# A change to a kernel

A Trainium2 kernel in raw Bass. Each change is traced through the code before it is run; then its result is given, and at the end why.

## The inputs

From the reference program:

~~~python
D_MODEL = 1024
BATCH = 1
SEQ = 256
DEPTH = 1
CHUNK = 64
N_MEM = 256
SB_HEADS = 8
SB_HEAD_DIM = 64
SB_WIDTH = SB_HEADS * SB_HEAD_DIM
SB_BLOCK = 128
CONV_CH = 256
CONV_WIDTH = 31
SSM_CH = 256
SSM_GROUP = 16
SSM_GROUPS = SSM_CH // SSM_GROUP
SSM_STATE = 64
MIX_WIDTH = SB_WIDTH + CONV_CH + SSM_CH
IN_PROJ = 3 * SB_WIDTH + 2 * CONV_CH + SSM_CH
XA_HEADS = 4
XA_HEAD_DIM = D_MODEL // XA_HEADS
XA_WIDTH = XA_HEADS * XA_HEAD_DIM
FFN_HIDDEN = ((int(math.ceil(8 * D_MODEL / 3)) + 255) // 256) * 256
EPS = 1e-6
DEPTH_2 = 2
GRID_W = 64
QBLOCK = 128
NORM_EPS = 1e-6
ROPE_THETA = 10000.0
NEG_INF = -1e30
MLA_HEADS = 8
MLA_Q_RANK = 384
MLA_KV_RANK = 256
MLA_NOPE = 64
MLA_ROPE = 32
MLA_V = 64
DIL_PAIRS = ((128, 1), (512, 4), (2048, 16))
DIL_HALF = 64
DIL_SLOTS = 4
DIL_GROUPS = len(DIL_PAIRS)
DIL_HEADS = DIL_SLOTS * DIL_GROUPS
DIL_HEAD_DIM = 64
GQA_HEADS = 16
GQA_KV_HEADS = 4
GQA_HEAD_DIM = 64
FFN_HIDDEN_2 = -(-8 * D_MODEL // (3 * 256)) * 256
def setup_inputs(seed=0):
    out = dict(first_inputs(seed))
    for name, value in second_inputs(seed + 1).items():
        if name != "x":
            out[name + "_2"] = value
    return out
def setup_inputs(seed=0):
    import zlib
    import numpy as np
    out = dict(_drawn_inputs(seed))
    spreads = {}
    factors = {'norm_mix_g': 2.799,
     'sb_q_norm_g': 8.0,
     'sb_k_norm_g': 8.0,
     'conv_ln_g': 5.487,
     'conv_ln_b': 5.408,
     'ssm_lam_re': 8.0,
     'branch_norm_g': 3.388,
     'norm_xa_g': 8.0,
     'norm_mem_g': 8.0,
     'xa_q_norm_g': 8.0,
     'xa_k_norm_g': 8.0,
     'norm_ffn_g': 4.391,
     'mix_norm_ab_2': 8.0,
     'mla_q_norm_2': 8.0,
     'mla_kv_norm_2': 8.0,
     'mix_norm_c_2': 8.0,
     'gqa_q_norm_2': 8.0,
     'gqa_k_norm_2': 8.0,
     'ffn_norm_2': 3.854,
     'final_norm_2': 2.837}
    for name, (base, spread) in spreads.items():
        noise = np.random.default_rng([zlib.crc32(name.encode()), seed]).standard_normal(out[name].shape)
        drawn = base * np.exp(spread * noise) if base else spread * noise
        out[name] = __import__('jax').numpy.asarray(drawn.astype(out[name].dtype))
    for name, factor in factors.items():
        out[name] = (out[name] * factor).astype(out[name].dtype)
    return out
~~~

## The kernel

This version passes the check below. Parts that the changes do not touch are left out, as marked.

~~~python
import math
from contextlib import ExitStack
import concourse.bass as bass
from concourse import mybir
F32 = mybir.dt.float32
F32R = mybir.dt.float32r
ALU = mybir.AluOpType
ACT = mybir.ActivationFunctionType
AX = mybir.AxisListType
P = 128
T = 256
TT = T // P
# ... lines 13 to 45 left out
        self.bank = {}
# ... lines 47 to 56 left out
    def tile(self, name, idx, engine, ends=None, bank=None):
        self.tile_no[name, idx] = self.tiles
        self.bank_no[name, idx] = len(self.ring)
        self.bank[name, idx] = len(self.ring) % 4 if bank is None else bank
# ... lines 61 to 95 left out
def make_plan():
# ... lines 97 to 151 left out
    p.piece(("gkv", 0))
    p.tile("gk", 0, "dve", None, 0)
    p.tile("gk", 1, "dve", ("gkv", 0), 1)
    for j, (b0, b1) in enumerate(((2, 3), (5, 6), (0, 1), (2, 3))):
        p.piece(("gq", j))
        p.tile("gq", 2 * j, "dve", None, b0)
        p.tile("gq", 2 * j + 1, "dve", ("gq", j), b1)
    p.piece(("gkv", 1))
    p.tile("gv", 0, "act", None, 5)
    p.tile("gv", 1, "act", ("gkv", 1), 6)
# ... lines 162 to 167 left out
def make_stats():
# ... lines 169 to 171 left out
    names += [("norm", 2, 0)]
    names += [("xq", h, 1) for h in range(4)]
    names += [("norm", 3, 0), ("norm", 4, 0), ("lat", 0, 2), ("lat", 1, 1), ("norm", 5, 0), ("norm", 6, 0)]
    names += [("g", j, 1) for j in G_ORDER]
    names += [("norm", 7, 0)]
# ... lines 177 to 229 left out
def build(nc, ins, out, consts, const_at, early_consts):
    plan = make_plan()
    stat_no, group_no = make_stats()
    pieces = plan.pieces
    ctx = ExitStack()
    with ctx:
# ... lines 236 to 239 left out
        bank = [ctx.enter_context(nc.psum_tensor(f"bank{i}", [P, 512], F32)) for i in range(8)]
# ... lines 241 to 249 left out
        ones = sb("ones", [P, P])
# ... lines 251 to 361 left out
        x_sum = sb("x_sum", [P, 512])
# ... lines 363 to 381 left out
        s_hf = sem("normed_ready"); s_hhi = sem("act_hi_ready"); s_h = sem("act_ready")
        s_res = sem("residual_ready")
        s_xsq = sem("x_squares_ready"); s_acc = sem("x_squares_added"); s_xss = sem("x_squares_summed")
        s_xhi = sem("x_hi_ready"); s_xlo = sem("x_lo_ready")
        s_colx = sem("x_rms_columns_out"); s_col = sem("x_rms_columns"); s_den = sem("mean_square_ready")
# ... lines 387 to 420 left out
        LOADS = {"gq": 4, "gqa_wo": 4}
# ... lines 422 to 476 left out
        def stat_release(n):
            name, idx = next(k for k, v in stat_no.items() if v == n)
            if name == "norm":
# ... lines 480 to 484 left out
            if name == "g":
                return ev["dve"], (plan.evac["gq", 2 * idx + 1] if idx < 4 else plan.evac["gk", 1])[1]
# ... lines 487 to 493 left out
        def _(sp):
# ... lines 495 to 503 left out
            PLAIN = {"wk": "xa_wk", "wv": "xa_wv", "w_out": "w_out", "wq": "xa_wq", "xa_wo": "xa_wo",
                     "gkv": "gqa_w_kv_2", "w_out_ab": "w_out_ab_2"}
            def load(name):
# ... lines 507 to 519 left out
                elif kind == "gq":
# ... lines 521 to 595 left out
                at_ = slice(512 * half, 512 * half + 512)
                sp.dma_start(by_token[:, 1, at_], y_tok[:, 1, at_]).then_inc(s_store, 16)
            sp.wait_ge(s_store, 48)
        @block.gpsimd
        def _(pool):
            pool.memset(ones[:], 1.0).then_inc(pool_step, 1)
            pool.memset(negones[:], -1.0).then_inc(pool_step, 1)
            pool.memset(eps[:], EPS).then_inc(pool_step, 1)
            pool.memset(conv_in, 0.0).then_inc(pool_step, 1)
            pool.wait_ge(s_landed[0], 16)
            pool.dma_start(m_tok, ins["mem"][0].rearrange("(t p) d -> p t d", p=P)).then_inc(s_mem, 16)
            for k, n in enumerate(("ssm_b_re", "ssm_b_im")):
                pool.dma_start(b_raw[:, k, :, :], ins[n][0].rearrange("(s g) q h -> (g q) s h", g=2)).then_inc(s_bc, 16)
            for k, n in enumerate(("ssm_c_re", "ssm_c_im")):
                pool.dma_start(c_raw[:, k, :, :], ins[n][0].rearrange("(a g) h q -> (g h) a q", a=2)).then_inc(s_bc, 16)
            pool.dma_start(pw2, ins["conv_pw2_w"][0].rearrange("(c p) n -> p c n", p=P)).then_inc(s_wsmall, 16)
            pool.dma_start(glu, ins["ssm_glu_w"][0].rearrange("(c p) n -> p c n", p=P)).then_inc(s_wsmall, 16)
            pool.wait_ge(s_toksq, 1)
            pool.wait_ge(s_tok[0], 1)
            pool.wait_ge(s_tr, TR_RAW + 4)
            pool.memset(b_nat, 0.0).then_inc(pool_step, 1)
            def add_squares(n):
                at_ = 4 * (n - 2)
                half = (x_sum[:, 0:T], x_sum[:, T:2 * T])
                pool.wait_ge(s_xsq, at_ + 2)
                if n > 2:
                    pool.wait_ge(s_xss, n - 2)
                pool.tensor_tensor(x_sum[:], hf[:, 0, :], hf[:, 1, :], ALU.add).then_inc(s_acc, 1)
                for j in range(2):
                    pool.wait_ge(s_xsq, at_ + 3 + j)
                    pool.wait_ge(s_acc, at_ + 1 + j)
                    pool.tensor_tensor(x_sum[:], x_sum[:], hf[:, j, :], ALU.add).then_inc(s_acc, 1)
                pool.wait_ge(s_acc, at_ + 3)
                pool.tensor_tensor(half[0], half[0], half[1], ALU.add).then_inc(s_acc, 1)
            add_squares(2)
            add_squares(3)
            pool.dma_start(late, consts[:, early_consts:]).then_inc(s_late, 16)
            for n in range(4, 8):
                add_squares(n)
            pool.dma_start(final_gain, ins["final_norm_2"].rearrange("(a n) -> a n", a=1).to_broadcast([P, D])).then_inc(s_gain, 16)
        @block.scalar
        def _(act):
            steps = [0]
            def step(instruction):
                steps[0] += 1
                instruction.then_inc(act_step, 1)
                act.wait_ge(act_step, steps[0])
            def split(g, h):
                landed, free = split_waits(g, h)
                if free is not None:
                    act.wait_ge(tile_done, free)
                act.wait_ge(s_landed[g % SLOTS], landed)
                n = half_words(g)
                act.activation(whi[g % SLOTS][:, h * n:h * n + n], raw[g % SLOTS][:, h * n:h * n + n], ACT.Copy)\
                   .then_inc(s_split_hi, 1)
            def after(name, idx):
                for g, h in plan.ends[name, idx]:
                    if g < len(pieces):
                        split(g, h)
            def tile_in(name, idx):
                act.wait_ge(tile_done, tile_value(name, idx))
                return ring_bank(name, idx)
            def evacuate(name, idx, dst, scale=1.0, rows=P, cols=T, first=0, follow=True):
                b = tile_in(name, idx)
                act.activation(dst, b[first:rows, 0:cols], ACT.Copy, scale=scale).then_inc(ev["act"], 1)
                if follow:
                    after(name, idx)
            def squares(stat, number, src, width):
                n = SQ[stat] + number
                if n >= 2:
                    act.wait_ge(s_ss, n - 1)
                act.activation(sq[:, n % 2, 0:width], src, ACT.Square).then_inc(s_sq, 1)
            def x_high(n, m):
                g_ = NORM_GAIN[n] + m
                act.wait_ge(s_res, XT[n] + m + 1)
                act.activation(mem_hi[:, m, :], xT[:, m, :], ACT.Copy, scale=col[:, g_:g_ + 1]).then_inc(s_xhi, 1)
            def x_rms_of(n):
                k, ss = stat_no["norm", n], bank[5 if n == 6 else 4][:, 0:T]
                act.wait_ge(s_xss, n - 1)
                act.wait_ge(*stat_release(k - 2))
                r = rms[:, k % 2, 0:T]
                if n in (2, 4, 6):
                    act.activation(x_eps[:], ss, ACT.Copy, scale=EPS / D, bias=EPS * EPS)
                act.activation(r, ss, ACT.Ln, scale=1.0 / D, bias=eps[:, 0:1]).then_inc(s_rms, 1)
                act.wait_ge(s_rms, 2 * k + 1)
                act.activation(x_rms[:], r, ACT.Exp, scale=-0.5).then_inc(s_rms, 1)
            def x_rms_columns(n):
                k = 1 if n == 4 else 2
                act.wait_ge(s_col, k)
                act.activation(x_rms_col[:], bank[3 + 2 * k][:, 0:4].rearrange("p (t k) -> p t k", t=2), ACT.Copy).then_inc(s_colx, 1)
                act.wait_ge(s_colx, k)
            def rms_from(stat, width=T):
                n = stat_no[stat]
                act.wait_ge(s_den, DEN[stat] + 1)
                r = rms[:, n % 2, 0:width]
                act.activation(r, r, ACT.Ln).then_inc(s_rms, 1)
                act.wait_ge(s_rms, 2 * n + 1)
                act.activation(r, r, ACT.Exp, scale=-0.5).then_inc(s_rms, 1)
            def rms_of(stat, src, count, width=T):
                n = stat_no[stat]
                groups = {"branch": 3 if stat[1] == 0 else 1, "lat": 2 if stat[1] == 0 else 1}.get(stat[0], 1)
                act.wait_ge(s_ss, SQ[stat] + groups)
                if n >= 2:
                    release = stat_release(n - 2)
                    act.wait_ge(*release)
                r = rms[:, n % 2, 0:width]
                act.activation(r, src, ACT.Ln, scale=1.0 / count, bias=eps[:, 0:1]).then_inc(s_rms, 1)
                act.wait_ge(s_rms, 2 * n + 1)
                act.activation(r, r, ACT.Exp, scale=-0.5).then_inc(s_rms, 1)
            def token_scale(which, tok, landed):
                for t in range(TT):
                    act.wait_ge(*landed[t])
                    act.activation((rms, v_sb)[t].rearrange("p a n -> p (a n)"), tok[:, t, :], ACT.Square,
                                   accum_out=tok_sums[:, which, t:t + 1]).then_inc(s_toksq, 1)
                act.wait_ge(s_toksq, 2 * which + 2)
                act.activation(tok_scale[:, which, :], tok_sums[:, which, :], ACT.Ln, scale=1.0 / D, bias=eps[:, 0:1])\
                   .then_inc(s_tokln, 1)
                act.wait_ge(s_tokln, which + 1)
                act.activation(tok_scale[:, which, :], tok_scale[:, which, :], ACT.Exp, scale=-0.5).then_inc(s_tokr, 1)
                act.wait_ge(s_tokr, which + 1)
            def normed_high(which, c):
                hi, gain = (act_hi, mem_hi)[which], (mix_gain, col[:, ROW["norm_mem_g"]:ROW["norm_mem_g"] + KC])[which]
                act.wait_ge(s_tr, (TR_X, TR_MEM)[which] + c + 1)
                act.activation(hi[:, c, :], bank[4 + c % 4][:, (c // 4) * T:(c // 4) * T + T], ACT.Copy,
                               scale=gain[:, c:c + 1]).then_inc(s_nhi, 1)
            act.dma_start(rows[0:KC, :], ins["norm_mix_g"].rearrange("a n -> (a n)").rearrange("(r p) -> r p", p=P)).then_inc(s_mix, 16)
            act.dma_start(cst[:, 0:P], consts[:, 0:P]).then_inc(s_ident, 16)
            act.dma_start(cst[:, P:], consts[:, P:early_consts]).then_inc(s_cst, 16)
            act.dma_start(tap_rows[0:62, :], ins["conv_dw_w"][0].rearrange("j (c p) -> (j c) p", p=P)).then_inc(s_rows, 16)
            act.dma_start(log_dt[:], ins["ssm_log_dt"][0:1, :].to_broadcast([P, 16])).then_inc(s_rows, 16)
            act.preload_act_table_set(LN_EXP_TABLES)
            act.wait_ge(pool_step, 4)
            act.wait_ge(s_tr, 1)
            act.activation(mix_gain[:], bank[4][:, 0:KC], ACT.Copy).then_inc(s_trev, 1)
            token_scale(0, x_tok, [(s_x[t], 16) for t in range(TT)])
            act.activation(sq.rearrange("p a n -> p (a n)"), x_tok[:, 1, :], ACT.Copy, scale=tok_scale[:, 0, 1:2])\
               .then_inc(s_tok[1], 1)
            act.wait_ge(s_trev, 1)
            for h in range(2):
                split(0, h)
                for c in range(4 * h, 4 * h + 4):
                    normed_high(0, c)
            for g in range(1, SLOTS):
                split(g, 0)
                split(g, 1)
            def sigmoid(x, dst):
                step(act.activation(dst, x, ACT.Exp, scale=-1.0))
                step(act.activation(dst, dst, ACT.Ln, bias=1.0))
                return act.activation(dst, dst, ACT.Exp, scale=-1.0)
            def coef(k):
                return ssm_col[:, k, :]
            dt_, lrdt, angle, mag, sin_, half_sin = (coef(k) for k in range(6))
            token_scale(1, m_tok, [(s_mem, 16)] * TT)
            act.activation(m_tok[:, 1, :], m_tok[:, 1, :], ACT.Copy, scale=tok_scale[:, 1, 1:2]).then_inc(s_tok[1], 1)
            for i in range(2):
                evacuate("u", i, u[:, i, :])
# ... lines 752 to 1075 left out
            x_rms_columns(4)
# ... lines 1077 to 1115 left out
            ffn_tail(1, 6, lambda: pair_squares("gk", "g", 0, 4, split_last=False))
            x_rms_of(6)
            rms_from(("g", 4), 512)
            after("gk", 1)
            x_rms_columns(6)
            for i in range(1, 5):
                if i > 1:
                    rms_from(("g", G_ORDER[i - 1]), 512)
                pair_squares("gq", "g", 2 * i - 2, G_ORDER[i], split_last=i < 4)
            def gv_out(t):
                evacuate("gv", t, gv[:, t, :], scale=x_rms_col[:, t, 0:1], follow=False)
            def attend_pairs(first, pairs):
                for i in range(pairs + 3):
                    if i == 1:
                        rms_from(("g", G_ORDER[4]), 512)
                        gv_out(0)
                        after("gq", 7)
# ... lines 1133 to 1175 left out
        def _(dve):
# ... lines 1177 to 1196 left out
            def rms_wait(stat):
                dve.wait_ge(s_rms, 2 * stat_no[stat] + 2)
# ... lines 1199 to 1265 left out
            def qk_norm(j):
                rms_wait(("qk", j))
                for k, n in enumerate("qk"):
                    gain = qscale[:, 0:1] if k == 0 else col[:, ROW["sb_k_norm_g"]:ROW["sb_k_norm_g"] + 1]
                    scaled(qkn[:, j, k, :], ring_bank(n, j)[:, 0:T], gain, stat_no["qk", j], k * T)\
# ... lines 1271 to 1386 left out
            def conv_norm():
                rms_wait(("ln", 0))
                for c in range(2):
                    g_ = ROW["conv_ln_g"] + c
                    last = scaled(conv_s[:, c, :], conv_y[:, c, :], col[:, g_:g_ + 1], stat_no["ln", 0])
# ... lines 1392 to 1404 left out
            def branch_scaled(k):
# ... lines 1406 to 1412 left out
                for c in range(2):
                    g_ = ROW["branch_norm_g"] + at_ + c
                    last = scaled(hf[:, k % 2, c * T:c * T + T], src[:, c, :], col[:, g_:g_ + 1], stat_no[stat])
# ... lines 1416 to 1422 left out
            for h in range(4):
# ... lines 1424 to 1430 left out
                for k in range(2):
                    g_ = ROW["xa_k_norm_g"] + k
                    scaled(xkn[:, 2 * h + k, :], ring_bank("xk", 2 * h + k)[:, 0:T], col[:, g_:g_ + 1],
                           stat_no["xk", h]).then_inc(ev["dve"], 1)
# ... lines 1435 to 1479 left out
            def mean_square(stat, src, count, k=1):
                n = stat_no[stat]
# ... lines 1482 to 1489 left out
            def xq_scaled(h):
                rms_wait(("xq", h))
                for k in range(2):
                    scaled(xqn[:, 2 * h + k, :], ring_bank("xq", 2 * h + k)[:, 0:T], qscale[:, 1 + k:2 + k],
                           stat_no["xq", h]).then_inc(ev["dve"], 1)
# ... lines 1495 to 1530 left out
            def feed_forward(f, n):
# ... lines 1532 to 1547 left out
                def chunk(i, first=False, last=False):
# ... lines 1549 to 1551 left out
                    if first:
                        dve.wait_ge(s_rms, 2 * stat_no["norm", n - 1] + 2)
# ... lines 1554 to 1606 left out
            def lat_norm(k):
# ... lines 1608 to 1611 left out
                for c in range(a, b):
                    g_ = ROW["mla_q_norm_2"] + c
                    last = scaled(hf[:, k % 2, (c - a) * T:(c - a) * T + T], lat[:, c, :], col[:, g_:g_ + 1], stat_no[stat])
# ... lines 1615 to 1692 left out
            def g_scaled(i):
                j = G_ORDER[i]
                name = "gq" if j < 4 else "gk"
# ... lines 1696 to 1698 left out
                for k in range(2):
                    scaled(gqn[:, j, k, :], ring_bank(name, n0 + k)[:, 0:T], gain, stat_no["g", j], k * T)\
# ... lines 1701 to 1705 left out
            after("gk", 1)
            for i in range(1, 4):
                g_mean(i)
                after("gq", 2 * i - 1)
                g_scaled(i)
                g_rotate(i - 1)
            def attend_pairs(first, pairs):
# ... lines 1713 to 1719 left out
                for i in range(pairs + 4):
# ... lines 1721 to 1745 left out
                    if i == pairs:
                        after("gq", 7)
# ... lines 1748 to 1759 left out
        def _(pe):
# ... lines 1761 to 1763 left out
                return pe.matmul(dst, w[1], a[0], start=False, stop=stop, **kw)
            def claim(name, idx, piece):
                g = plan.piece_no[piece]
                pe.wait_ge(s_split_lo, max(split_value(g, 0), split_value(g, 1)))
                for tile in reversed(plan.ring[:plan.bank_no[name, idx]]):
                    if plan.bank[tile] == plan.bank[name, idx]:
                        evac_wait(pe, *tile)
                        break
                return ring_bank(name, idx)
            def project(name, idx, piece, c0, act=None, rows=P, cols=P, h_first=None, x_first=None, needs=(), hooks={}):
                b = claim(name, idx, piece)
                kc, _ = piece_shape(piece)
                hi, lo = weights(piece)
                a_hi, a_lo = act or (act_hi, act_lo)
                for k in range(kc):
                    if h_first is not None and k % 2 == 0:
                        pe.wait_ge(s_h, h_first + k // 2 + 1)
                    if x_first is not None:
                        pe.wait_ge(s_xlo, XT[x_first] + k + 1)
                    if k in hooks:
                        hooks[k]()
                    for tile, value in needs:
                        if tile == k:
                            pe.wait_ge(s_olo, value)
                    last = three(b[0:cols, 0:T], (hi[:, k, c0:c0 + cols], lo[:, k, c0:c0 + cols]),
                                 (a_hi[:, k, :], a_lo[:, k, :]), k == 0, k == kc - 1)
                last.then_inc(tile_done, 1)
            def project_abreast(n, tiles):
                views = []
                for name, idx, piece, c0 in tiles:
                    b = claim(name, idx, piece)
                    hi, lo = weights(piece)
                    views.append((b[:, 0:T], hi[:, :, c0:c0 + P], lo[:, :, c0:c0 + P]))
                for k in range(KC):
                    pe.wait_ge(s_xlo, XT[n] + k + 1)
                    for b, hi, lo in views:
                        last = three(b, (hi[:, k, :], lo[:, k, :]), (mem_hi[:, k, :], mem_lo[:, k, :]), k == 0, k == KC - 1)
                        if k == KC - 1:
                            last.then_inc(tile_done, 1)
            def x_rms_columns(n):
                pe.wait_ge(s_rms, 2 * stat_no["norm", n] + 2)
                for t in range(TT):
                    last = plain(bank[5 if n == 4 else 7][:, 2 * t:2 * t + 2], x_rms[0:1, t * P:t * P + P], ones[0:1, 0:2], t == 0, t == 1)
                last.then_inc(s_col, 1)
            def project_tokens(name, idx, piece, t, act=None, h_first=None, hooks={}):
                b = claim(name, idx, piece)
                kc, n = piece_shape(piece)
                hi, lo = weights(piece)
                a_hi, a_lo = act or (act_hi, act_lo)
                for k in range(kc):
                    at_ = slice(t * P, t * P + P)
                    if k in hooks:
                        hooks[k]()
                    pe.matmul(b[:, 0:n], a_hi[:, k, at_], hi[:, k, :], start=k == 0, stop=False)
                    pe.matmul(b[:, 0:n], a_hi[:, k, at_], lo[:, k, :], start=False, stop=False)
                    last = pe.matmul(b[:, 0:n], a_lo[:, k, at_], hi[:, k, :], start=False, stop=k == kc - 1)
                last.then_inc(tile_done, 1)
            def plain(dst, w, a, start=True, stop=True):
                return pe.matmul(dst, w, a, start=start, stop=stop, skip_group_check=True)
            def sum_squares(stat, number, dst, tiles, first, last, matrix=None, claimed=False):
                n = SQ[stat] + number
                pe.wait_ge(s_sq, n + 1)
                k = stat_no[stat]
                if first and number == 0 and k and not claimed:
                    pe.wait_ge(s_rms, 2 * k - 1)
                if matrix is not None:
                    ins_ = plain(dst, matrix, sq[:, n % 2, 0:512], first, last)
                else:
                    for i in range(tiles):
                        ins_ = plain(dst, ones[:], sq[:, n % 2, i * T:i * T + T], first and i == 0, last and i == tiles - 1)
                ins_.then_inc(s_ss, 1)
            def norm_sums(n, number, dst=None):
                sum_squares(("norm", n), number, dst if dst is not None else bank[4][:, 0:T], 2,
                            number == 0, number == 3)
            def norm_sum(n):
                pe.wait_ge(s_acc, 4 * (n - 2) + 4)
                pe.wait_ge(s_rms, 2 * stat_no["norm", n] - 1)
                plain(bank[5 if n == 6 else 4][:, 0:T], ones[:], x_sum[:, 0:T]).then_inc(s_xss, 1)
            def keep_clock(count, b=7):
                for _ in range(count):
                    plain(bank[b][:, 0:P], ones[:], ones[:])
            def token_transposes(tok, which, tiles):
                for t in range(TT):
                    pe.wait_ge(s_tok[t], which + 1)
                for c in tiles:
                    if c >= 4:
                        pe.wait_ge(s_nlo, KC * which + c - 3)
                    for t in range(TT):
                        last = pe.transpose(bank[4 + c % 4][:, (c // 4) * T + t * P:(c // 4) * T + t * P + P],
                                            tok[t][:, c * P:c * P + P], ident)
                    last.then_inc(s_tr, 1)
            pe.wait_ge(s_ident, 16)
            pe.wait_ge(s_mix, 16)
            pe.transpose(bank[4][:, 0:KC], rows[0:KC, :], ident[0:KC, 0:KC]).then_inc(s_tr, 1)
            for t in range(TT):
                pe.wait_ge(s_x[t], 16)
                for c in range(KC):
                    last = pe.transpose(bank[c // 2][:, (c % 2) * T + t * P:(c % 2) * T + t * P + P],
                                        x_tok[:, t, c * P:c * P + P], ident)
                    if t == TT - 1 and c % 2:
                        last.then_inc(s_tr, 1)
            pe.wait_ge(s_trev, 1)
            x_scaled = [x.rearrange("p a n -> p (a n)") for x in (hf, sq)]
            token_transposes(x_scaled, 0, range(4))
            pe.wait_ge(pool_step, 4)
            pe.wait_ge(s_raw, 2)
            for c in range(KC):
                if c % 4 == 0:
                    pe.wait_ge(s_split_lo, split_value(0, c // 4))
                pe.wait_ge(s_nlo, c + 1)
                w = [x[:, c, :] for x in weights(("w_in", "u", 0))]
                for i in range(2):
                    last = three(ring_bank("u", i)[:, 0:T], [x[:, P * i:P * i + P] for x in w],
                                 (act_hi[:, c, :], act_lo[:, c, :]), c == 0, c == KC - 1)
                    if c == KC - 1:
                        last.then_inc(tile_done, 1)
                if c < 4:
                    token_transposes(x_scaled, 0, (c + 4,))
            pe.wait_ge(s_raw, 4)
            pe.wait_ge(s_cst, 16)
            pe.wait_ge(s_rows, 16 * ROW_DMAS)
            pe.transpose(bank[3][:, 0:ROWS], rows[0:ROWS, :], ident[0:ROWS, 0:ROWS])
            pe.transpose(bank[3][:, T:T + 62], tap_rows[0:62, :], ident[0:62, 0:62]).then_inc(s_tr, 1)
            for n in ("cb", "ca"):
                for i in range(2):
                    if (n, i) == ("cb", 1):
                        pe.wait_ge(s_trev, 3)
                    project(n, i, ("w_in", n, 0), P * i)
                token_transposes([m_tok[:, t, :] for t in range(TT)], 1, range(4) if n == "cb" else range(4, KC))
            def ssm_matrices():
                pe.wait_ge(s_bc_nat, 1)
                for k in range(2):
                    for a in range(2):
                        pe.transpose(bank[5][:, (2 * k + a) * P:(2 * k + a) * P + P],
                                     b_nat[:, k, 4 * a:4 * a + 4, :].rearrange("p s c -> p (s c)"), ident)
                        last = pe.transpose(bank[6][:, (2 * k + a) * P:(2 * k + a) * P + P],
                                            c_nat[:, k, a, :, :].rearrange("p g q -> p (g q)"), ident)
                last.then_inc(s_bcT, 1)
            def inputs_of(s):
                a, r = s // 4, slice(32 * (s % 4), 32 * (s % 4) + 32)
                if s == 0:
                    pe.wait_ge(s_bc_ev, 2)
                    evac_wait(pe, "u", 1)
                if s == 1:
                    pe.wait_ge(s_cvp, 1)
                b = bank[bu_bank(s)]
                if s >= 3:
                    pe.wait_ge(s_bu_ev, s)
                for k in range(2):
                    last = plain(b[:, k * T:k * T + T], bT[r, k, a, :], u[r, a, :], k == 0, k == 1)
                last.then_inc(s_bu, 1)
            def outputs_of(q):
                pe.wait_ge(s_state, q + 1)
                if q:
                    pe.wait_ge(s_sbev, (q + 1) // 2)
                if q == 2:
                    pe.wait_ge(s_y, 1)
                for i, (part, pr) in enumerate(((0, 1), (0, 3), (1, 0), (1, 2))):
                    for k in range(2):
                        s = 2 * q + k
                        r = slice(32 * (s % 4), 32 * (s % 4) + 32)
                        last = plain(bank[7][r, T:2 * T], cT[:, part, s, :], prod[pr][:, k, :], i == 0, i == 3)
                last.then_inc(s_yq, 1)
            def conv_taps(c):
# ... lines 1928 to 1930 left out
                for j in range(TAPS):
                    s = j % 2
                    b = conv_banks[s][:, c * T:c * T + T]
                    for i in range(4):
                        r, to = slice(32 * i, 32 * i + 32), 32 * ((i + s) % 4)
                        last = plain(b[to:to + 32, :], conv_diag[r, c, j, :], conv_in[r, c, j:j + T], c == 0 and j < 2, c == 1 and j >= TAPS - 2)
                last.then_inc(s_cv, 1)
            def conv_sum():
                pe.wait_ge(s_cvp, 1)
                plain(conv_banks[0][:], ident2[:, 32:32 + P], conv_part, False, True).then_inc(s_cvs, 1)
# ... lines 1941 to 1958 left out
            def scores_of(h):
# ... lines 1960 to 1967 left out
                plain(b[:, 0:T], k[:, 0:P], q, True, False)
                plain(b[:, T:T + P], k[:, P:T], q[:, P:T], False, False)
                plain(b[:, 0:P], ident, seen, False, False)
                plain(b[:, T:T + P], ident, seen, False, True).then_inc(s_z, 1)
            def sums_of(h):
                b, l = bank[5 + h % 2], zt[:, h % 2, :]
                pe.wait_ge(s_l, h + 1)
                plain(b[:, 0:T], negtri, l[:, 0:T], False, False)
                plain(b[:, P:T], negones[:], l[:, T:T + P], False, False)
                plain(b[:, T:T + P], negtri, l[:, T:T + P], False, True).then_inc(s_incl, 1)
            def values_of(h):
# ... lines 1979 to 1988 left out
                plain(bank[7][r, 0:T], v_sb[:, 0, 64 * h:64 * h + 64], w[:, 0:T], True, False)
                plain(bank[7][r, P:T], v_sb[:, 1, 64 * h:64 * h + 64], w[:, T:T + P], False, True).then_inc(s_sbo, 1)
# ... lines 1991 to 1995 left out
            def gated(m0):
                for m in range(m0, m0 + 2):
                    for k in range(2):
                        last = plain(bank[4][:, (m - m0) * T:(m - m0) * T + T], glu[:, k, m * P:m * P + P], ssm_y[:, k, :],
                                     k == 0, k == 1)
                last.then_inc(s_glu, 1)
            def side_work(h, slot):
                if (h, slot) == (4, SLOT_A):
                    pe.wait_ge(s_cvy, 1)
                    pe.wait_ge(s_rms, 2 * stat_no["xk", 3] + 1)
                    for c in range(2):
                        last = plain(bank[4][:, 0:T], ones[:], conv_y[:, c, :], c == 0, c == 1)
# ... lines 2008 to 2010 left out
                if (h, slot) == (5, SLOT_A):
                    pe.wait_ge(s_wsmall, 32)
                    pe.wait_ge(s_rms, 2 * stat_no["ln", 0] + 1)
                    gated(2)
                if (h, slot) == (5, SLOT_B):
                    pe.wait_ge(s_conv, CONV_OUT)
                    pe.wait_ge(s_ssm_act, 1)
                    for m in range(2):
                        for k in range(2):
                            last = plain(bank[4][:, m * T:m * T + T], pw2[:, k, m * P:m * P + P], conv_s[:, k, :],
# ... lines 2021 to 2033 left out
            for h in range(8):
# ... lines 2035 to 2046 left out
                if h < 3:
                    pe.wait_ge(s_rms, 2 * stat_no["xk", h] + 1)
# ... lines 2049 to 2076 left out
            for h in range(4):
                for k in range(2):
                    project("xq", 2 * h + k, ("wq", h), P * k, XN, x_first=2 if h == k == 0 else None)
                    if h == 0 and k == 1:
                        norm_sum(2)
# ... lines 2082 to 2111 left out
            def cross_scores(h, b):
# ... lines 2113 to 2115 left out
                for l in range(TT):
                    for k in range(2):
                        last = plain(b[:, l * T:l * T + T], xqn[:, 2 * h + k, l * P:l * P + P], xkn[:, 2 * h + k, :],
                                     k == 0, k == 1)
                return last
            def cross_values(h, b, pT):
                if h == 0:
                    evac_wait(pe, "xv", 7)
                for d in range(2):
                    for m in range(TT):
                        last = plain(b[:, d * T:d * T + T], xv[:, m, 256 * h + P * d:256 * h + P * d + P], pT[:, m, :],
# ... lines 2127 to 2132 left out
            def feed_forward(f, n, before):
# ... lines 2134 to 2136 left out
                def hidden(i, j, value, first=False):
# ... lines 2138 to 2143 left out
                    for g in range(2):
                        for k in range(KC):
# ... lines 2146 to 2152 left out
                            if first and j == 0 and g == 1 and k == 3:
                                norm_sum(n)
# ... lines 2155 to 2168 left out
                def output_tokens(j, value, hidden_value, end=False):
# ... lines 2170 to 2172 left out
                    for t in range(TT):
                        for half in range(2):
                            b, of, to = bank[4 + 2 * t + half], slice(t * P, t * P + P), slice(512 * half, 512 * half + 512)
                            plain(b[:], hid_hi[:, j, of], w[0][:, to], False, False)
                            plain(b[:], hid_hi[:, j, of], w[1][:, to], False, False)
                            last = plain(b[:], hid_lo[:, j, of], w[0][:, to], False, end)
# ... lines 2179 to 2182 left out
                def x_by_tokens():
                    pe.wait_ge(s_rms, 2 * stat_no["norm", n] + 1)
                    for c in range(KC):
                        for t in range(TT):
                            at_ = slice((c % 4) * P, (c % 4) * P + P)
                            plain(bank[4 + 2 * t + c // 4][:, at_], xT[:, c, t * P:t * P + P], ident, c % 4 == 0, False)
# ... lines 2189 to 2224 left out
            project_abreast(4, [("lat", i, ("ab", "lat", i // 2), P * (i % 2)) for i in range(4)])
            norm_sum(4)
# ... lines 2227 to 2230 left out
            for n in ("dq", "dk"):
                for i in range(6):
# ... lines 2233 to 2235 left out
                    if (n, i) == ("dq", 1):
                        x_rms_columns(4)
            for i in range(6):
                project_tokens("dv", i, ("ab", "dv", i // 2), i % 2, XN)
            def swapped(n, x, rw, k):
# ... lines 2241 to 2246 left out
                plain(dst, m, x).then_inc(s_rot, 1)
# ... lines 2248 to 2257 left out
                    mla_swapped((3, 6).index(h))
            for h in range(8):
                project("mk", h, ("ukv", 0), P * h, (act_hi[:, 3:5, :], act_lo[:, 3:5, :]))
                if h in (1, 5):
                    mla_swapped(2 + (1, 5).index(h))
            def mla_scores(h, b):
                pe.wait_ge(s_rd, h // 2 + 2)
                if h == 0:
                    pe.wait_ge(s_rq, 1)
                if h < 2:
                    evac_wait(pe, "mk", 6 + h)
                if h == 3:
                    evac_wait(pe, "mv", 1)
                for l in range(TT):
                    last = plain(b[:, l * T:l * T + T], mqT[0:96, h, l * P:l * P + P], mkT[0:96, h, :])
                return last
            for h in range(2):
                mla_scores(h, score_bank(4 + h)).then_inc(s_score, 1)
            for t in range(TT):
                b = claim("mv", t, ("ukv", 0))
                ws = [w.rearrange("p c (h n) -> p c h n", h=8)[:, :, :, 64:128] for w in weights(("ukv", 0))]
                at_ = slice(t * P, t * P + P)
                for k in range(2):
                    for i, (a, w) in enumerate(((act_hi, ws[0]), (act_hi, ws[1]), (act_lo, ws[0]))):
                        last = pe.matmul(b[:].rearrange("p (h n) -> p h n", h=8), a[:, 3 + k, at_], w[:, k, :, :],
                                         start=k == 0 and i == 0, stop=k == 1 and i == 2)
                last.then_inc(tile_done, 1)
            def mla_values(h, b, pT):
                r = slice(64 * (h % 2), 64 * (h % 2) + 64)
                for m in range(TT):
                    last = plain(b[r, 0:T], mv[:, m, 64 * h:64 * h + 64], pT[:, m, :], m == 0, m == 1)
                return last
            def dil_scores(s):
                r = slice(64 * (s % 2), 64 * (s % 2) + 64)
                for g in range(3):
                    if s:
                        pe.wait_ge(s_dbias, 3 * s - 2 + g)
                    elif g == 2:
                        pe.wait_ge(s_exp, 11)
                    c = 2 * g + s // 2
                    for l in range(TT):
                        last = plain(bank[DIL_BANKS[g]][:, l * T:l * T + T], dq[r, c, l * P:l * P + P], dk[r, c, :])
                    last.then_inc(s_dscore, 1)
            attend(4, 8, mla_scores, mla_values, probs, probsT, lambda i: (4 + i // 2, i % 2 == 0), 2, 2,
                   lambda: dil_scores(0))
            for s in range(4):
                r = slice(64 * (s % 2), 64 * (s % 2) + 64)
                if s < 3:
                    dil_scores(s + 1)
                pe.wait_ge(s_dp, 2 * s + 2)
                for g in range(3):
                    n = 3 * s + g
                    if n >= 2:
                        pe.wait_ge(s_dpte, n - 1)
                    for l in range(TT):
                        for m in range(TT):
                            last = pe.transpose(bank[3 + n % 2][:, m * T + l * P:m * T + l * P + P],
                                                dprobs2[:, s % 2, l, g * T + m * P:g * T + m * P + P], ident)
                    last.then_inc(s_dpt, 1)
                if s == 0:
                    pe.wait_ge(s_olo, OHI[7])
                for g in range(3):
                    pe.wait_ge(s_dpte, 3 * s + g + 1)
                    for m in range(TT):
                        head = 4 * g + s
                        last = plain(bank[5 + s // 2][r, 0:T], dv[:, m, 64 * head:64 * head + 64], dprobsT[:, g, m, :],
                                     g == 0 and m == 0, g == 2 and m == 1)
                last.then_inc(s_do, 1)
            residual_projection("w_out_ab", 5, ((0, OHI["dil", 0]), (5, OHI["dil", 1])))
            feed_forward(1, 5, "w_out_ab")
            def g_swapped(i):
                j = G_ORDER[i]
                evac_wait(pe, *(("gq", 2 * j + 1) if j < 4 else ("gk", 1)))
                if i == 0:
                    pe.wait_ge(s_colx, 2)
# ... lines 2333 to 2344 stand in the diff
                    evac_wait(pe, "gq", 5 + 2 * tile)
                pe.wait_ge(s_rd, 5 + G_ORDER.index(tile // 2) + 1)
                for l in range(TT):
                    for half in range(2):
                        r = slice(64 * half, 64 * half + 64)
                        last = plain(b[half][:, l * T:l * T + T], gqn[r, tile // 2, tile % 2, l * P:l * P + P],
                                     gqn[r, 4, tile // 4, :])
                        if l == TT - 1:
                            last.then_inc(s_score, 1)
            def gqa_values(tile, b, pT):
                for m in range(TT):
                    for half in range(2):
                        kv = 2 * (tile // 4) + half
                        last = plain(b[64 * half:64 * half + 64, 0:T], gv[:, m, 64 * kv:64 * kv + 64], pT[half][:, m, :],
                                     m == 0, m == 1)
                        if m == TT - 1:
                            last.then_inc(s_o, 1)
            def attend_pairs(first, pairs):
                for i in range(1, pairs + 3):
                    if i < pairs:
                        a = first + 2 * i
                        if i >= 2:
                            pe.wait_ge(s_exp, a - 2)
                        gqa_scores(i, (score_bank(a), score_bank(a + 1)))
                    if 2 <= i < pairs + 2:
                        a = first + 2 * (i - 2)
                        if i == 2:
                            g_swapped(4)
                            evac_wait(pe, "gv", 1)
                        pe.wait_ge(s_p, a + 2)
                        for half in range(2):
                            if i >= 3:
                                pe.wait_ge(s_pte, a + half - 1)
                            for l in range(TT):
                                for m in range(TT):
                                    last = pe.transpose(bank[4 + half][:, m * T + l * P:m * T + l * P + P],
                                                        gprobs[:, (a + half) % 4, l, m * P:m * P + P], ident)
                            last.then_inc(s_pt, 1)
                    if i >= 3:
                        c = i - 3
                        a = first + 2 * c
                        pe.wait_ge(s_pte, a + 2)
                        if c == 1:
                            pe.wait_ge(s_turn, 1)
                        if c >= 2:
                            pe.wait_ge(s_olo, OHI[8 + c - 2])
                        gqa_values(c, bank[6 + c % 2], (gprobsT[:, a % 4, :, :], gprobsT[:, (a + 1) % 4, :, :]))
            gqa_scores(0, (score_bank(12), score_bank(13)))
            project_tokens("gv", 0, ("gkv", 1), 0, XN, hooks={4: lambda: g_sum(4)})
            project_tokens("gv", 1, ("gkv", 1), 1, XN, hooks={2: lambda: g_swapped(3)})
            attend_pairs(12, 8)
            residual_projection("gqa_wo", 7, ((0, OHI[14]), (7, OHI[15])))
            feed_forward(2, 7, "gqa_wo")
_INS = [
    "x", "mem", "norm_mix_g", "w_in", "sb_q_norm_g", "sb_k_norm_g", "conv_dw_w", "conv_dw_b", "conv_ln_g",
    "conv_ln_b", "conv_pw2_w", "ssm_lam_re", "ssm_lam_im", "ssm_log_dt", "ssm_b_re", "ssm_b_im", "ssm_c_re",
    "ssm_c_im", "ssm_d", "ssm_glu_w", "branch_norm_g", "w_out", "norm_xa_g", "norm_mem_g", "xa_wq", "xa_wk",
    "xa_wv", "xa_q_norm_g", "xa_k_norm_g", "xa_wo", "norm_ffn_g", "ffn_w_in", "ffn_w_out", "mix_norm_ab_2",
    "w_in_ab_2", "mla_q_norm_2", "mla_kv_norm_2", "mla_w_uq_2", "mla_w_ukv_2", "w_out_ab_2", "mix_norm_c_2",
    "gqa_w_q_2", "gqa_w_kv_2", "gqa_q_norm_2", "gqa_k_norm_2", "gqa_w_o_2", "ffn_norm_2", "ffn_w_in_2",
    "ffn_w_out_2", "final_norm_2",
]
def make_program(nc, shapes):
    table, const_at, early = constant_table()
    ins = {n: nc.dram_tensor(f"in_{n}_dram", shapes[n], F32, kind="ExternalInput").ap() for n in _INS}
    consts = nc.dram_tensor("consts_dram", table.shape, F32, kind="ExternalInput").ap()
    out = nc.dram_tensor("out_0_dram", (1, T, D), F32, kind="ExternalOutput").ap()
    build(nc, ins, out, consts, const_at, early)
    return table
def kernel(**inputs):
    import numpy as _np
    import concourse.bacc as _bacc
    from concourse.bass_utils import run_bass_kernel_spmd as _run
    nc = _bacc.Bacc("TRN2", target_bir_lowering=False, num_devices=1)
    arrays = {f"in_{n}_dram": _np.ascontiguousarray(inputs[n]) for n in _INS}
# ... lines 2420 to 2423 left out
~~~

## The check

Each version is built for the chip and then run in the instruction-level simulator with its race detector on. The run must end, and the outputs must be finite and agree with the reference within bounds. A version can fail by a data race, a semaphore race, a deadlock, NaN or inf, wrong values, a read of memory that it has not written, or a refusal by the build. The simulator fills memory that was never written with NaN and refuses most reads of bytes that still belong to an earlier tile.

## Change 1, to the kernel above

~~~diff
--- before.py
+++ after.py
@@ -2333,12 +2333,12 @@
                 swapped(5 + i, gqn[:, j, :, :].rearrange("p k t -> p (k t)"), P, 2)
             def g_sum(i):
                 sum_squares(("g", G_ORDER[i]), 0, bank[4][:], 2, True, True, blocks, claimed=i == 0)
-            project_abreast(6, [("gk", k, ("gkv", 0), P * k) for k in range(2)])
-            GQ_HOOKS = ({4: lambda: g_sum(0), 6: lambda: norm_sum(6)}, {4: lambda: x_rms_columns(6)},
-                        {4: lambda: g_sum(1)}, {4: lambda: g_swapped(0)},
-                        {4: lambda: g_sum(2)}, {4: lambda: g_swapped(1)},
-                        {4: lambda: g_sum(3)}, {4: lambda: g_swapped(2)})
-            for n in range(8):
+            project_abreast(6, [("gk", k, ("gkv", 0), P * k) for k in range(2)]
+                            + [("gq", k, ("gq", 0), P * k) for k in range(2)])
+            GQ_HOOKS = {2: {4: lambda: g_sum(0), 6: lambda: norm_sum(6)}, 3: {4: lambda: x_rms_columns(6)},
+                        4: {2: lambda: g_sum(1), 5: lambda: g_swapped(0)}, 5: {4: lambda: g_sum(2)},
+                        6: {2: lambda: g_swapped(1), 5: lambda: g_sum(3)}, 7: {4: lambda: g_swapped(2)}}
+            for n in range(2, 8):
                 project("gq", n, ("gq", n // 2), P * (n % 2), XN, hooks=GQ_HOOKS[n])
             def gqa_scores(tile, b):
                 if tile < 2:
~~~

### Trace

1. The diff, hunk by hunk.
   - `project_abreast(6, ...)` grows from two tiles to four: gk0, gk1, gq0, gq1. It touches pieces ("gkv",0) and ("gq",0), `s_split_lo`, `s_xlo`, `tile_done` and four PSUM banks.
   - `GQ_HOOKS` becomes a dict with keys 2 to 7. The hooks of old tiles 0 and 1 move to tiles 2 and 3: `g_sum(0)` (bank 4), `norm_sum(6)`, `x_rms_columns(6)` (bank 7). Later `g_sum` and `g_swapped` hooks shift too.
   - The loop becomes `range(2, 8)`.

2. Tile numbering. The plan registers gk0, gk1, gq0, gq1, then gq2 onward. In abreast the last trip k=7 increments `tile_done` in list order, then gq2 to gq7 follow. Eight gq tiles and two gk tiles are each counted once, and every `tile_value` keeps its meaning. `GQ_HOOKS[n]` has an entry for n=2..7. This closes.

3. Banks of the abreast group. The plan gives gk0=0, gk1=1 and, from `((2, 3), (5, 6), (0, 1), (2, 3))`, gq0=2, gq1=3. The four groups are in distinct banks, so one `first_mm` cannot clear another's bits. `claim` waits for the last ring tile of each bank. Whether the feed-forward tail uses banks 2 and 3 outside the ring lies in left-out lines. The operands `mem_hi`/`mem_lo` are guarded per chunk by `pe.wait_ge(s_xlo, XT[n] + k + 1)`.

4. Can the claim on piece ("gq",0) block? It needs that piece's split before the squares of gk. `split` is driven by ends of earlier pieces, `SLOTS` apart. `SLOTS` and the body of `ffn_tail` are left out. The earlier `project_abreast(4, ...)` already consumes two pieces together, which shows at least two slots; nothing printed establishes a block here.

5. gq2 now. `claim("gq", 2, ("gq", 1))` returns bank 5 (j=1, b0=5). `project` writes `b[0:cols, 0:T]`, columns 0..255 on 128 partitions.
   - k=0: start is true, and the group opens.
   - k=1..3: accumulate.
   - k=4: hook `g_sum(0)` writes bank 4; gq2 is untouched.
   - k=6: the hook runs before the matmuls of k=6: `norm_sum(6)`.
   Question: where does that hook write? Its line is `plain(bank[5 if n == 6 else 4][:, 0:T], ones[:], x_sum[:, 0:T])`, so bank 5, columns 0..255, with default start=True. These are gq2's own columns, all 128 partitions. The six chunks' partial sum is overwritten.

6. What follows on both engines. `norm_sum(6)` increments `s_xss` to 5. ACT's `x_rms_of(6)` waits `act.wait_ge(s_xss, n - 1)`, i.e. 5, then reads `bank[5 if n == 6 else 4][:, 0:T]` twice: the `x_eps` Copy and the Ln. Meanwhile PE continues with the three matmuls of k=6 and of k=7 into the same bytes. Is there a PE wait on ACT's reads? `project` has none here: `h_first` and `x_first` are None and there is no hook at 7. The next PE wait on `s_rms` for norm 6 is `x_rms_columns(6)` in gq3 at k=4, after gq2 has finished. In the old order that wait stood in gq1, before gq2 touched bank 5; the move removed that protection. The accesses are unordered. The Trainium skill's PSUM page says that TensorE writing while ScalarE reads one bank and quadrant is a collision, which the hardware does not arbitrate.

7. Values. Even with lucky timing, gq2 ends as sum of squares plus chunks 6 and 7, since after `first_mm` later matmuls accumulate. Query tile 2 is certainly wrong, and the norm reciprocal may be wrong too. This is a second consequence of the same fault.

8. Could a stall come before it? gq2's claim needs piece ("gq",1) split. If that split were opened by the end of ("gkv",0), ACT would do it only in `after("gk", 1)`, after `x_rms_of(6)`, which waits for the hook behind this claim. That happens only if `SLOTS` is 2, as ("gq",1) is two pieces after ("gkv",0). The value is left out, so a deadlock remains possible and unproved.

9. Remaining hooks.
   - gq3 (bank 6) has `x_rms_columns(6)` in bank 7: disjoint.
   - gq4 (bank 0) waits for gk0's evacuation, whose statistic came from `g_sum(0)` in gq2: already issued.
   - gq6 (bank 2) waits for gq0's evacuation, which needs `g_sum(1)`, now in gq4 at k=2: earlier, so no cycle.
   - `g_sum(3)` in gq6 at k=5 needs squares of gq6's predecessors in `G_ORDER`; that order is left out.

10. Weighing. The bank 5 overlap is certain from printed lines: PE writes race ACT reads between gq2's k=6 and its end. The race detector meets it before any output comparison. Wrong values rank second, and a slot deadlock is only conditional on an unseen constant. The forecast is a data race on PSUM bank 5.

Verdict before the run: it fails with a data race (chance of passing: 3 in 100).

### Result

The version failed with a data race.

~~~text
PsumBankConflict: PSUM bank conflict (core 0): Activation READ(bank5) and the earlier PE WRITE(bank5) both use PSUM bank 5, partitions 0-31, and nothing orders them: the earlier instruction is PE instruction #5524 and engine Activation is only synchronized with PE instructions through #5520.
Prior Instruction I-8610 :  PE Matmult out=[dt.float32@bank5_set:[[512, 128], [1, 256]]] in=[dt.float32r@mem_pair_set+1792:[[4096, 128], [1, 256]], dt.float32r@whi2_set+1792:[[2048, 128], [1, 128]]] start_tensor_calc=False stop_tensor_calc=False tile_size=(128, 128) tile_position=(0, 0) 
Current Instruction I-1850 : ACT Activation wait:S[normed_ready]>=7 out=[dt.float32@x_eps_set:[[256, 128], [1, 256]]] in=[dt.float32@bank5_set:[[512, 128], [1, 256]], 0.000000000001, 0.0000000009765625, 0] func=ActivationFunctionType.Copy 
~~~

## Trying a fix

Steps 5 and 6 found this fault: the ACT reader is the `x_eps` Copy in `x_rms_of(6)`, and the PE writer is gq2's k=7 matmul, offset 1792. The sum needs a bank without an open tile; bank 7 next serves `x_rms_columns(6)`, already behind the `s_rms` wait.

~~~diff
--- before.py
+++ after.py
@@ -671,5 +671,5 @@
                 act.activation(mem_hi[:, m, :], xT[:, m, :], ACT.Copy, scale=col[:, g_:g_ + 1]).then_inc(s_xhi, 1)
             def x_rms_of(n):
-                k, ss = stat_no["norm", n], bank[5 if n == 6 else 4][:, 0:T]
+                k, ss = stat_no["norm", n], bank[7 if n == 6 else 4][:, 0:T]
                 act.wait_ge(s_xss, n - 1)
                 act.wait_ge(*stat_release(k - 2))
@@ -1839,5 +1839,5 @@
                 pe.wait_ge(s_acc, 4 * (n - 2) + 4)
                 pe.wait_ge(s_rms, 2 * stat_no["norm", n] - 1)
-                plain(bank[5 if n == 6 else 4][:, 0:T], ones[:], x_sum[:, 0:T]).then_inc(s_xss, 1)
+                plain(bank[7 if n == 6 else 4][:, 0:T], ones[:], x_sum[:, 0:T]).then_inc(s_xss, 1)
             def keep_clock(count, b=7):
                 for _ in range(count):
~~~

Writer and reader move together to bank 7, so gq2 keeps bank 5 and its partial sum. `x_rms_columns(6)` overwrites bank 7 only after both steps of `x_rms_of(6)`, and `g_swapped(0)` follows it. Counts stay as they were. The risks are a left-out reader of the sum in bank 5, an unfinished feed-forward use of bank 7, and a stall among the moved hooks; the `s_xlo` waits likely cover the second. Chance of passing: 85 in 100.

The patched version passed the check.

In the check the sum met no conflict in bank 7, neither with the feed-forward tail, which the try had named as a risk and whose use of the bank is partly in left-out lines, nor with `x_rms_columns(6)`. The patched version was not run on a chip. The patch cures the fault, adds no wait and keeps the whole change. Neither bank line was tested alone. Giving gq2 another bank in `make_plan` is another place, untried. Exchanging the banks of gq2 and gq3 would not be enough: gq3 would open bank 5 at its k=0, before the `s_rms` wait at its k=4.

## Why change 1 failed

The deciding rule is the Trainium skill's PSUM page: two engines may not use one bank and quadrant at once, and the hardware does not arbitrate. A start=True write also replaces the partial sum in the columns that it writes. The bank fixed in this helper is therefore safe only if no open tile holds any columns of that bank and quadrant, and if ACT's reads are ordered before the next PE write to that bank and quadrant.

Before the change `norm_sum(6)` ran inside gq0, in bank 2, and the `s_rms` wait of `x_rms_columns(6)` in gq1 came before gq2 opened bank 5. In the patched version the same wait precedes the next write to bank 7.

A chip would be harmed: code order alone overwrites gq2's partial sum, and the overlap can collide.

The trace in hindsight. The forecast was right. Steps 5 and 6 decided it, and both hold: the hook's bank expression against gq2's planned bank 5, then the missing PE wait before k=6 and k=7. Recounted: `s_xss` reaches 5 over n=2 to 6, and six chunks precede the hook.

Step 7's wrong gq2 follows from the code but was not reached by the run; the patched version lacks it, its sum being in bank 7. Step 8 rested on the left-out `SLOTS`. The operand `whi2_set` points to at least three slots, and the patched version keeps this issue order without deadlock, which settles that doubt for the check. Steps 3 and 4 also left open bodies unseen, and step 9 the order in `G_ORDER`; the pass met no fault there.

To carry over. When a side computation's hook is moved into another projection, compare its fixed PSUM bank with the bank of the tile open at that point. Also find the wait that used to separate the other engine's read from that bank's next matmul.
